# A change to a kernel

A Trainium2 kernel in Tile for eight cores. Each change is traced through the code before it is run; then its result is given, and at the end why.

## The inputs

From the reference program:

~~~python
D_MODEL = 1024
BATCH = 1
SEQ = 256
DEPTH = 2
GRID_W = 64
CTX_LEN = 256
D_MIX = D_MODEL
NA_HEADS = 8
NA_HEAD_DIM = 64
NA_WIDTH = NA_HEADS * NA_HEAD_DIM
NA_KR = 8
NA_KC = 16
DN_HEAD_DIM = 128
DN_WIDTH = D_MIX - NA_WIDTH
DN_HEADS = DN_WIDTH // DN_HEAD_DIM
DN_CONV = 5
DN_CHUNK = 64
ROPE_THETA = 10000.0
D_FF_DENSE = 2816
N_EXPERTS = 8
TOP_K = 2
D_FF_EXPERT = 3584
N_DENSE = (DEPTH + 1) // 2
N_MOE = DEPTH // 2
DEEPNORM_ALPHA = (2.0 * DEPTH) ** 0.25
DEEPNORM_BETA = (8.0 * DEPTH) ** -0.25
P_IN = 3 * NA_WIDTH + 4 * DN_WIDTH + 4 * DN_HEADS
LN_EPS = 1e-5
RMS_EPS = 1e-6
kernel_name = 'hybrid_natten_gdn_moe_diffusion_block'
_drawn_inputs = setup_float32
def setup_float32(seed: int = 0) -> dict:
    key = jax.random.key(0)
    ks = jax.random.split(key, 32)
    f32 = jnp.float32
    D = D_MODEL
    def nrm(k, shape, s):
        return jax.random.normal(k, shape, f32) * s
    dt = jnp.exp(jax.random.uniform(ks[9], (DEPTH, 2, DN_HEADS), f32, math.log(1e-3), math.log(1e-1)))
    return {
        'x': nrm(ks[0], (BATCH, SEQ, D), 1.0),
        'c': nrm(ks[1], (BATCH, D), 1.0),
        'ctx': nrm(ks[2], (BATCH, CTX_LEN, D), 1.0),
        'c_ctx': nrm(ks[3], (D,), 1.0),
        'w_mod': nrm(ks[4], (DEPTH, D, 6 * D), 0.5 * D ** -0.5),
        'b_mod': nrm(ks[5], (DEPTH, 6 * D), 0.02),
        'w_in': nrm(ks[6], (DEPTH, D, P_IN), D ** -0.5),
        'dn_conv_w': nrm(ks[7], (DEPTH, DN_CONV, 3 * DN_WIDTH), DN_CONV ** -0.5),
        'dn_a_log': jnp.log(jax.random.uniform(ks[8], (DEPTH, 2, DN_HEADS), f32, 1.0, 16.0)),
        'dn_dt_bias': dt + jnp.log(-jnp.expm1(-dt)),
        'dn_norm_g': 1.0 + nrm(ks[10], (DEPTH, DN_HEAD_DIM), 0.02),
        'na_rpb': nrm(ks[11], (DEPTH, NA_HEADS, 2 * NA_KR - 1, 2 * NA_KC - 1), 0.1),
        'na_out_g': 1.0 + nrm(ks[12], (DEPTH, NA_WIDTH), 0.02),
        'w_out': nrm(ks[13], (DEPTH, D_MIX, D), DEEPNORM_BETA * D_MIX ** -0.5),
        'ln1_g': 1.0 + nrm(ks[14], (DEPTH, D), 0.02),
        'ln1_b': nrm(ks[15], (DEPTH, D), 0.02),
        'ln2_g': 1.0 + nrm(ks[16], (DEPTH, D), 0.02),
        'ln2_b': nrm(ks[17], (DEPTH, D), 0.02),
        'ffn_w_gate': nrm(ks[18], (N_DENSE, D, D_FF_DENSE), D ** -0.5),
        'ffn_w_up': nrm(ks[19], (N_DENSE, D, D_FF_DENSE), D ** -0.5),
        'ffn_w_down': nrm(ks[20], (N_DENSE, D_FF_DENSE, D), DEEPNORM_BETA * D_FF_DENSE ** -0.5),
        'moe_router': nrm(ks[21], (N_MOE, D, N_EXPERTS), D ** -0.5),
        'moe_w_gate': nrm(ks[22], (N_MOE, N_EXPERTS, D, D_FF_EXPERT), D ** -0.5),
        'moe_w_up': nrm(ks[23], (N_MOE, N_EXPERTS, D, D_FF_EXPERT), D ** -0.5),
        'moe_w_down': nrm(ks[24], (N_MOE, N_EXPERTS, D_FF_EXPERT, D), DEEPNORM_BETA * D_FF_EXPERT ** -0.5),
    }
def setup_float32(seed=0):
    import zlib
    import numpy as np
    out = dict(_drawn_inputs(seed))
    spreads = {}
    factors = {'b_mod': 3.564, 'dn_a_log': 4.161, 'dn_norm_g': 44.786, 'na_rpb': 8.0, 'na_out_g': 26.511}
    for name, (base, spread) in spreads.items():
        noise = np.random.default_rng([zlib.crc32(name.encode()), seed]).standard_normal(out[name].shape)
        drawn = base * np.exp(spread * noise) if base else spread * noise
        out[name] = __import__('jax').numpy.asarray(drawn.astype(out[name].dtype))
    for name, factor in factors.items():
        out[name] = (out[name] * factor).astype(out[name].dtype)
    return out
def setup_inputs():
    return {k: jnp.asarray(v).astype(jnp.bfloat16) for k, v in setup_float32(0).items()}
~~~

## The kernel

This version passes the check below. Parts that the changes do not touch are left out, as marked.

~~~python
import math
from contextlib import ExitStack
import ml_dtypes
import numpy as np
import concourse.bass as bass
import concourse.tile as tile
from concourse import mybir
BF = mybir.dt.bfloat16
F32 = mybir.dt.float32
AF = mybir.ActivationFunctionType
OP = mybir.AluOpType
AX = mybir.AxisListType
RG = [list(range(8))]
C8 = ("core_a", "core_b", "hbm")
ALPHA = 4.0 ** 0.25
# ... lines 16 to 27 left out
def _consts():
    i = np.arange(128)
    ident = np.eye(128)
# ... lines 31 to 42 left out
    iota = np.tile(np.arange(256)[None, :], (128, 1))
    cb = np.concatenate([ident, ones, flip, mrev, low, iota], 1).astype(ml_dtypes.bfloat16)
# ... lines 45 to 72 left out
def _body(nc, tc, ins, outs, es):
    pid = nc.partition_id()
    d = pid % 2
    h = pid // 2
    V, S, G, T = nc.vector, nc.scalar, nc.gpsimd, nc.tensor
    dma = nc.sync.dma_start
# ... lines 79 to 83 left out
    cp = es.enter_context(tc.sbuf_pool(name="cp", bufs=1))
    mm = es.enter_context(tc.sbuf_pool(name="mm", bufs=1))
    pp = es.enter_context(tc.psum_pool(name="pp", bufs=8))
    KB8 = 8192
    WB = 13 * KB8
    def M(name, shape, dt, off):
        return mm.tile(shape, dt, name=name, tag=name, offset=off)
    class Arena:
        def __init__(self, base, end):
            self.cur, self.end = base, end
        def tile(self, shape, dt, name=None, tag=None):
            n = int(np.prod(shape[1:])) * (2 if dt == BF else 4)
            off = self.cur
            self.cur += (n + 31) // 32 * 32
            assert self.cur <= self.end, (name, self.cur, self.end)
            return M(name, shape, dt, off)
    NOSYNC = mybir.DependencyInfo(mybir.DependencyClass.NoSync, mybir.DependencyReason.DATA)
    def after(inst, *on):
        for o in on:
            tc.add_manual_dep(inst.ins, o.ins.name, NOSYNC, reason="order on the engine")
        return inst
    EXPLN, EXPTANH, SILU = "natural_log_exp_and_others", "exp_and_others", "silu_and_others"
# ... lines 106 to 108 left out
    def gate(inst, on):
        if on is not None:
            tc.add_manual_dep(inst.ins, on.ins.name, SYNC, reason="order of loads")
        return inst
    def ps(shape, dt=F32, tag="a", bufs=4):
        return pp.tile(shape, dt, name="ps" + tag, tag=tag, bufs=bufs)
    def pn(shape, dt=F32):
        return ps(shape, dt, "n", 2)
    def warm(rhs, n):
        p = ps([128, 512], F32, "n", 2)
        for _ in range(n):
            T.matmul(p[:, 0:rhs.shape[1]], ident, rhs, start=True, stop=True)
    def pz_(shape, dt=F32):
        return ps(shape, dt, "b", 2)
    def xchg(out, in_, **pat):
        xchgs([out[:]], [(out[:], in_[:])], **pat)
# ... lines 125 to 131 left out
    def xchg2(pairs, **pat):
        with tc.collective(replica_groups=RG, shared_outs=[o for o, _ in pairs], sems=len(pairs)) as cc:
            incs = [cc.remote_dma_broadcast_einops(o, i, remote_sem=r, **pat) for r, (o, i) in zip(cc.sems, pairs)]
            for r, (o, _), n in zip(cc.sems, pairs, incs):
                cc.wait_inc(r, n, acquire=[o])
    wmp = [None, None]
    cv = cp.tile([128, 2, 8], BF, name="cv")
    dma(out=cv[:, 0, :], in_=ins["c_ctx"][:].rearrange("(k p) -> p k", p=128))
    dma(out=cv[:, 1, :], in_=ins["c"][0].rearrange("(k p) -> p k", p=128))
    cb = cp.tile([128, 1024], BF, name="cb")
# ... lines 142 to 144 left out
    ident = cb[:, 0:128]
# ... lines 146 to 148 left out
    low, iota = cb[:, 640:768], cb[:, 768:1024]
    m16T, m16N, moff = cd[:, 1024:1152], cd[:, 1152:1280], cd[:, 1280:1408]
    incl = cf[:, 0:128]
    identf, onesf, iota8 = cg[:, 0:128], cg[:, 128:256], cg[:, 256:264]
# ... lines 153 to 157 left out
    e6, e5, e46, one = (ct[:, k:k + 1] for k in range(4))
# ... lines 159 to 164 left out
    def load_wmod(l, half, on=None):
        wl = wmB if half else wmA
        src = ins["w_mod"][l].rearrange("(k p) f -> p k f", p=128)
        wl[l] = M(f"wm{'AB'[half]}{l}", [128, 8, 512 if half else 256], BF, half * 4096)
        gate(dma(out=wl[l][:], in_=src[:, :, bass.ds(2048 + pid * 512, 512) if half else bass.ds(pid * 256, 256)]), on)
    bm = cp.tile([128, 2, 6], BF, name="bm")
    def load_bmod(half):
        for l in range(2):
            src = ins["b_mod"][l, bass.ds(2048 + pid * 512, 512) if half else bass.ds(pid * 256, 256)]
            dma(out=bm[:, l, 2:6] if half else bm[:, l, 0:2], in_=src.rearrange("(m p) -> p m", p=128))
    load_wmod(0, 0)
    load_bmod(0)
    dma(out=cb[:, 0:128], in_=cb_d[:, 0:128])
    modA = [cp.tile([128, 8, 4], F32, name=f"modA{l}") for l in range(2)]
    modB = [cp.tile([128, 8, 8], F32, name=f"modB{l}") for l in range(2)]
    scv = cp.tile([128, 8, 2], BF, name="scv")
    th0 = cp.tile([128, 2, 8], F32, name="th0")
    th_ = S.activation(th0[:], cv[:], AF.Tanh, scale=0.5)
    t60 = actset(EXPLN, th_)
    V.scalar_tensor_tensor(scv[:].rearrange("p k v -> p v k"), th0[:], 1.0, cv[:], OP.add, OP.mult)
    msnd = {}
    def mod_mm(l, half):
        n, wl, o = (4, wmB, 2) if half else (2, wmA, 0)
        p = pz_([128, n, 2])
# ... lines 189 to 191 left out
        snd = cp.tile([128, 2 * n], F32, name=f"msnd{l}{half}")
        msnd[l, half] = snd
        return V.scalar_tensor_tensor(snd[:].rearrange("p (m v) -> p m v", v=2), p[:], 0.5,
                                      bm[:, l, o:o + n].unsqueeze(2).to_broadcast([128, n, 2]), OP.mult, OP.add)
    def mod_x(l, half):
        xchg((modB if half else modA)[l], msnd[l, half], repeat="R p c -> S p R c")
    def mv(l, j):
        t, o = (modA[l], j) if j < 2 else (modB[l], j - 2)
        return t[:].rearrange("p r (m v) -> p (r m) v", v=2)[:, 8 * o:8 * o + 8, :]
    xar = Arena(WB + 50 * 1024, WB + 63 * 1024)
    xn_ = xar.tile([128, 4, 1024], BF, name="xnat")
    dma(out=xn_[:, 0:2, :], in_=ins["ctx"][0].rearrange("(t p) f -> p t f", p=128))
    xo_ = xar.tile([64, 1024], BF, name="xonat")
    def load_small_w(l, eng, on=None):
        w = {}
        ld = lambda **kw: gate(eng.dma_start(**kw), on)
        w["cv"] = cp.tile([128, 3, 5], BF, name=f"wcv{l}")
        cvs = ins["dn_conv_w"][l].rearrange("j c -> c j")
        for g in (1, 0, 2):
            ld(out=w["cv"][:, g, :], in_=cvs[bass.ds(512 * g + h * 128, 128), :], allow_slow_non_contiguous=True)
        w["da"] = cp.tile([128, 2], BF, name=f"wda{l}")
        for q, nm in enumerate(("dn_dt_bias", "dn_a_log")):
            s_ = ins[nm][l].rearrange("a b -> (a b)")[bass.ds(d * 4 + h, 1)]
            ld(out=w["da"][:, q:q + 1], in_=bass.AP(tensor=s_.tensor, offset=s_.offset, ap=[[0, 128], [1, 1]]))
        w["rp"] = cp.tile([128, 2, 256], BF, name=f"wrp{l}")
        rt = ins["na_rpb"]
        for qt in range(2):
            for rr in range(2):
                r = 2 * qt + rr
                off = l * 465 + (7 - r) * 31 + 15 - 63
                ld(out=w["rp"][rr * 64:(rr + 1) * 64, qt, :].rearrange("p (a b) -> p a b", a=4),
                   in_=bass.AP(tensor=rt[0].tensor, offset=off, ap=[[1, 64], [31, 4], [1, 64]]))
        return w
    def load_in_w(l, w, soff, on=None, first=False):
        ld = lambda **kw: gate(dma(**kw), on)
        src = ins["w_in"][l].rearrange("(k p) f -> p k f", p=128)
        w["dn"] = M(f"wdn{l}", [128, 8, 384], BF, soff)
        w["vba"] = cp.tile([128, 8, 80], BF, name="wvba", tag="wvba")
        w["qk"] = M(f"wqk{l}", [128, 8, 128], BF, soff + 6144)
        def dn(g):
            ld(out=w["dn"][:, :, g * 128:(g + 1) * 128], in_=src[:, :, bass.ds(1536 + 512 * g + h * 128, 128)])
        dn(1)
        ld(out=w["vba"][:, :, 64:80], in_=src[:, :, 3584:3600])
        ld(out=w["vba"][:, :, 0:64], in_=src[:, :, bass.ds(1024 + pid * 64, 64)])
        if first:
            ld(out=cf[:], in_=cf_d[bass.ds(d * 128, 128), :])
        dn(0)
        dn(2)
        if first:
            ld(out=cd[:], in_=cd_d[bass.ds(d * 128, 128), :])
            ld(out=cg[:], in_=cg_d[:])
            ld(out=xo_[0:32, :], in_=ins["ctx"][0][bass.ds(pid * 32, 32), :])
            ld(out=xo_[32:64, :], in_=ins["x"][0][bass.ds(pid * 32, 32), :])
            ld(out=cb[:, 128:], in_=cb_d[:, 128:])
        ld(out=w["qk"][:, :, 0:64], in_=src[:, :, bass.ds(pid * 64, 64)])
        ld(out=w["qk"][:, :, 64:128], in_=src[:, :, bass.ds(512 + pid * 64, 64)])
    def load_out_w(l, w, zoff, ooff, on=None):
        ld = lambda **kw: gate(dma(**kw), on)
        src = ins["w_in"][l].rearrange("(k p) f -> p k f", p=128)
        w["z"] = M(f"wz{l}", [128, 8, 512], BF, zoff)
        ld(out=w["z"][:], in_=src[:, :, 3072:3584])
        w["o"] = M(f"wo{l}", [128, 8, 1024], BF, ooff)
        for q in range(2):
            ld(out=w["o"][:, 4 * q:4 * q + 4, :],
               in_=ins["w_out"][l][512 * q:512 * q + 512, :].rearrange("(r p) f -> p r f", p=128))
    w0 = load_small_w(0, G)
    w1 = {}
    dma(out=xn_[:, 2:4, :], in_=ins["x"][0].rearrange("(t p) f -> p t f", p=128))
    msnd0 = mod_mm(0, 0)
    mod_x(0, 0)
    load_in_w(0, w0, 4 * KB8, msnd0, True)
    vec = {}
    for nm in ("ln1_g", "ln1_b", "ln2_g", "ln2_b"):
        vec[nm] = cp.tile([128, 2, 8], BF, name="v" + nm)
    vec["dng"] = cp.tile([128, 2], BF, name="vdng")
    vec["nag"] = cp.tile([128, 2, 4], BF, name="vnag")
    dngf = cp.tile([128, 2], F32, name="dngf")
    rtr = cp.tile([128, 8, 8], BF, name="rtr")
    fw = {}
    def load_later(on):
        ld = lambda **kw: gate(dma(**kw), on)
        ld(out=vec["dng"][:], in_=ins["dn_norm_g"][:, :].rearrange("l p -> p l"), allow_slow_non_contiguous=True)
        load_wmod(0, 1, on)
        load_bmod(1)
        load_out_w(0, w0, 5 * KB8, 6 * KB8, on)
        for nm in ("ln1_g", "ln1_b", "ln2_g", "ln2_b"):
            for l in range(2):
                ld(out=vec[nm][:, l, :], in_=ins[nm][l].rearrange("(k p) -> p k", p=128), allow_slow_non_contiguous=True)
        for l in range(2):
            ld(out=vec["nag"][:, l, :], in_=ins["na_out_g"][l].rearrange("(r p) -> p r", p=128), allow_slow_non_contiguous=True)
        ld(out=rtr[:], in_=ins["moe_router"][0].rearrange("(k p) e -> p k e", p=128))
        for q, nm in enumerate(("gate", "up")):
            fw[nm] = M("f" + nm, [128, 8, 352], BF, (8 + q) * KB8)
            ld(out=fw[nm][:], in_=ins["ffn_w_" + nm][0].rearrange("(k p) f -> p k f", p=128))
# ... lines 286 to 291 stand in the diff
        E = V
        i_ = E.tensor_copy(wcf[:], w["cv"][:].rearrange("p g j -> p (g j)"))
        if on is not None:
            gate(i_, on)
        dg = M(f"dg{l}", [128, 15, 128], BF, WB + 74 * 1024)
        for q in range(15):
            E.tensor_scalar(dg[:, q, :], ident, wcf[:, q:q + 1], None, OP.mult)
        dgs.append(dg)
    def make_rp(w):
        G.tensor_tensor(w["rp"][:], w["rp"][:], mrev.unsqueeze(1).to_broadcast([128, 2, 256]), OP.add)
    ET_ = mybir.EngineType
    pe_order = lambda: tc.manual_schedule(engines={ET_.PE})
    es1 = ExitStack()
    es1.enter_context(pe_order())
    pxs = [ps([128, 2, 512], BF) for k2 in range(4)]
    for t in range(4):
        for k in range(8):
            T.transpose(pxs[k // 2][:, k % 2, t * 128:(t + 1) * 128], xn_[:, t, k * 128:(k + 1) * 128], ident)
    warm(xn_[:, 0, 0:512], 4)
    sc1p = cp.tile([128, 8, 2], F32, name="sc1p")
    g0 = V.tensor_scalar(sc1p[:], mv(0, 1), 1.0, None, OP.add)
    load_later(g0)
    hT = M("hT0", [128, 8, 512], BF, 3 * KB8)
    for k in range(8):
        for v in range(2):
            src = pxs[k // 2][:, k % 2, v * 256:(v + 1) * 256]
            dst = hT[:, k, v * 256:(v + 1) * 256]
            if v or k % 4 == 3:
                hev = V.tensor_scalar(dst, src, sc1p[:, k, v:v + 1], mv(0, 0)[:, k, v:v + 1], OP.mult, OP.add)
            else:
                S.activation(dst, src, AF.Identity, scale=sc1p[:, k, v:v + 1], bias=mv(0, 0)[:, k, v:v + 1])
    xoT = cp.tile([128, 8, 64], F32, name="xoT")
    hown = cp.tile([128, 8, 64], BF, name="hown")
    tmpo = xar.tile([128, 8, 64], F32, name="tmpo")
    def b32(ap):
        return ap.unsqueeze(3).to_broadcast([128, 8, 2, 32])
    def v4(t):
        return t[:].rearrange("p k (v t) -> p k v t", v=2)
    def own_tokens():
        p = pn([128, 8, 64], BF)
        for k in range(8):
            T.transpose(p[:, k, :], xo_[:, k * 128:(k + 1) * 128], cb[0:64, 0:64])
        V.tensor_copy(xoT[:], p[:])
        G.tensor_tensor(v4(tmpo), v4(xoT), b32(sc1p[:]), OP.mult)
        G.tensor_tensor(v4(hown), v4(tmpo), b32(mv(0, 0)), OP.add)
    dbg = DEBUG or {}
    def dump(name, ap):
        if name in dbg:
            shp = list(ap.shape)
            t = nc.dram_tensor("dbg_" + name, shp, ap.dtype, kind="ExternalOutput")
            nc.sync.dma_start(out=t[tuple(slice(None) for _ in shp)], in_=ap)
    dump("hT", hT[:])
    def mixer(l, w, rhs_all, rhs_lat, lhs_tile, h_own, hook, tset, xres, extra):
        nW = 64 if l == 0 else 32
        early = Arena(WB, WB + 13 * 1024)
        pool = Arena(WB + 13 * 1024, WB + 74 * 1024)
        late = Arena(WB, WB + 13 * 1024)
        nd = lambda nm, shape, dt=BF: pool.tile(shape, dt, name=f"{nm}_{l}")
        ne = lambda nm, shape, dt=BF: early.tile(shape, dt, name=f"{nm}_{l}")
        nl = lambda nm, shape, dt=BF: late.tile(shape, dt, name=f"{nm}_{l}")
        two = lambda nm, shape, dt: [nd(nm + "a", shape, dt), nd(nm + "b", shape, dt)]
# ... lines 353 to 359 left out
        bc = lambda m: m.unsqueeze(1).to_broadcast([128, 4, 128])
# ... lines 361 to 366 left out
        def proj(g):
            p = ps([128, 512])
# ... lines 369 to 376 left out
            for v in (1, 0):
                e_ = (V.tensor_copy if v else S.copy)(pad[:, g, v, 2:258], p[:, v * 256:(v + 1) * 256])
                ev = e_ if v else ev
            return ev if g == 1 else e_
        pe_ = proj(1)
        pv = pz_([128, 4, 80])
# ... lines 383 to 387 left out
        e_ = proj(2)
        bg = nd("bg", [128, 2, 2, 2], F32)
        ba5 = ba[:].rearrange("p (v c) w e -> p v c w e", v=2)
        for c in range(2):
            V.tensor_copy(bg[:, :, c, :].unsqueeze(2).unsqueeze(4),
                          ba5[:, :, bass.ds(d * (1 - 2 * c) + c, 1), :, bass.ds(d * 4 + h, 1)])
        bgf = bg[:].rearrange("p v c w -> p (v c) w")
        daf = nd("daf", [128, 2], F32)
        after(V.tensor_copy(daf[:], w["da"][:]), pe_)
        nea = nd("nea", [128, 1], F32)
        after(S.activation(nea[:], daf[:, 1:2], AF.Exp), tset)
        xg = nd("xg", [128, 4], F32)
        V.tensor_scalar(xg[:], bgf[:, :, 1], daf[:, 0:1], None, OP.add)
# ... lines 401 to 403 left out
        after(S.activation(ex[:], ex[:], AF.Exp, scale=-1.0), tset)
        lnx = nd("lnx", [128, 2, 4], F32)
        ln_ = after(S.activation(lnx[:], ex[:], AF.Ln, bias=one), tset)
        beta = nd("beta", [128, 4], F32)
        S.activation(beta[:], lnx[:, 0, :], AF.Exp, scale=-1.0)
# ... lines 409 to 435 left out
        for v in (1, 0):
            uf = us[v][:].rearrange("p s g c -> p (s g c)")
            for c in range(2):
# ... lines 439 to 443 left out
                pf = p[:].rearrange("p g c -> p (g c)")
                th.append(after(S.activation(thts[c][:], pf, AF.Tanh, scale=0.5), t0))
                V.scalar_tensor_tensor(uf[:, bass.ds(c * 384 + d * (384 * (1 - 2 * c)), 384)], thts[c][:], 1.0, pf, OP.add, OP.mult)
            if v == 0:
                t6 = actset(EXPLN, *th)
# ... lines 449 to 540 left out
        def ptr(jn):
            v, qt = jobs[jn]
            nk, pb = (4 if v else 2), pbs[jn % 2]
            pt = pn([128, 4, 128], BF)
# ... lines 545 to 624 left out
        tiles = {}
# ... lines 626 to 673 left out
        xchg(nar, nas, rearrange="R p S f -> S p R f")
# ... lines 675 to 737 left out
        xchg(dnr, dns, rearrange="R p S f -> S p R f")
        def wout(half, rhs):
            py = [ps([128, 4, nW]) for _ in range(2)] if half else [ps([128, 8, nW])]
# ... lines 741 to 768 left out
        py = wout(1, dnn)
        late2.mark, late2.t6, late2.dl, late2.na = late.mark, late.t6, late.dl, late.na
# ... lines 771 to 773 left out
    def resid_ln(l, nW, xres, py, gate, tset, pool, u, A, B, out, fused=False, lo=False):
        nv = nW // 32
        zd = BF if lo else F32
        zs = pool.tile([128, 8, 2, nW], BF, name="zs" + u)
        z0 = pool.tile([128, 8, nW], F32, name="z" + u)
        r4 = lambda a: a.rearrange("p k (v t) -> p k v t", v=nv)
        z = zs[:, :, 0, :] if lo else z0[:]
        p = ps([128, 2, nW])
        k1 = 0
        for y in py:
            n, k0 = y.shape[1], k1
            k1 += n
            ks = slice(k0, k1)
            V.tensor_tensor(r4(z0[:, ks]), r4(y), gate[:, ks].unsqueeze(3).to_broadcast([128, n, nv, 32]), OP.mult)
            if fused:
                V.tensor_tensor(z[:, ks], xres[:, ks], z0[:, ks], OP.add)
            else:
                V.scalar_tensor_tensor(z[:, ks], xres[:, ks], ALPHA, z0[:, ks], OP.mult, OP.add)
            if not lo:
                V.tensor_copy(zs[:, ks, 0, :], z[:, ks])
            S.activation(zs[:, ks, 1, :], z[:, ks], AF.Square)
            for k in range(k0, k1):
                T.matmul(p[:], onesn[1024][:], zs[:, k, :, :], start=(k == 0), stop=(k == 7))
        mu = pool.tile([128, nW], zd, name="mu" + u)
        rs = pool.tile([128, nW], zd, name="rs" + u)
        st = pool.tile([128, 2, nW], F32, name="st" + u)
        S.activation(st[:, 0, :], p[:, 0, :], AF.Square)
        V.tensor_copy(mu[:], p[:, 0, :])
        V.tensor_tensor(st[:, 1, :], p[:, 1, :], st[:, 0, :], OP.subtract)
        V.tensor_scalar(st[:, 1, :], st[:, 1, :], 0.0, None, OP.max)
        after(S.activation(st[:, 1, :], st[:, 1, :], AF.Ln, bias=e5), tset)
        pool.last = S.activation(rs[:], st[:, 1, :], AF.Exp, scale=-0.5)
        u1 = pool.tile([128, 8, nW], zd, name="u1" + u)
        u2 = pool.tile([128, 8, nW], zd, name="u2" + u)
        V.tensor_tensor(u1[:], z, bw(mu[:], nW), OP.subtract)
        V.tensor_tensor(u2[:], u1[:], A, OP.mult)
        u3 = pool.tile([128, 8, nW], zd, name="u3" + u)
        V.tensor_tensor(u3[:], u2[:], bw(rs[:], nW), OP.mult)
        h_ = V.tensor_tensor(out[:], u3[:], B, OP.add)
        return u1, bw(rs[:], nW), h_
    def expand(src, nW, dt, nm):
        t = cp.tile([128, 8, nW], dt, name=nm, tag="e" + nm[-1])
        nv = nW // 32
        V.tensor_copy(t[:].rearrange("p k (v t) -> p k v t", v=nv), src.unsqueeze(3).to_broadcast([128, 8, nv, 32]))
        return t[:]
    def coefs(lm, jsh, jsc, gname, bname, lv, pool, nm):
        a = pool.tile([128, 8, 2], F32, name=nm + "a")
        b = pool.tile([128, 8, 2], F32, name=nm + "b")
        s1 = pool.tile([128, 8, 2], F32, name=nm + "s")
        V.tensor_scalar(s1[:], mv(lm, jsc), 1.0, None, OP.add)
        gv = vec[gname][:, lv, :].unsqueeze(2).to_broadcast([128, 8, 2])
        bv = vec[bname][:, lv, :].unsqueeze(2).to_broadcast([128, 8, 2])
        V.tensor_tensor(a[:], s1[:], gv, OP.mult)
        V.tensor_tensor(s1[:], s1[:], bv, OP.mult)
        V.tensor_tensor(b[:], s1[:], mv(lm, jsh), OP.add)
        if lv:
            return expand(a[:, :, 1:2], 32, F32, nm + "A"), expand(b[:, :, 1:2], 32, F32, nm + "B")
        return expand(a[:], 64, BF, nm + "A"), expand(b[:], 64, BF, nm + "B")
    def affine_x(out, z, l, pre, nW, pool, E=None):
# ... lines 833 to 835 left out
        i_ = E.tensor_tensor(out[:], z[0][:], vec[pre + "_g"][:, l, :].unsqueeze(2).to_broadcast([128, 8, nW]), OP.mult)
        after(i_, z[2])
        E.tensor_tensor(t[:], out[:], z[1], OP.mult)
        return E.tensor_tensor(out[:], t[:], vec[pre + "_b"][:, l, :].unsqueeze(2).to_broadcast([128, 8, nW]), OP.add)
    def hook0(e_):
        load_wmod(1, 0, e_)
        load_wmod(1, 1, e_)
        w1.update(load_small_w(1, nc.sync, e_))
# ... lines 844 to 846 left out
    py, xa, late = mixer(0, w0, lambda k: hT[:, k, :], None, lambda k, ti: hT[:, k, ti * 128:(ti + 1) * 128],
                         lambda k: hown[:, k, :], hook0, t60, xoT[:], extra)
    load_in_w(1, w1, 2 * KB8, late.mark)
    ca = cp
    h2 = cp.tile([128, 8, 64], BF, name="h2", tag="th")
    A1, B1 = coefs(0, 3, 4, "ln1_g", "ln1_b", 0, ca, "cA")
    z = resid_ln(0, 64, xa[:], [p[:] for p in py], mv(0, 2), late.t6, late, "m0", A1, B1, h2, fused=True, lo=True)
    far = Arena(WB + 24 * 1024, WB + 58 * 1024)
    hg = M("hg", [128, 8, 8, 64], BF, WB)
    hgv = lambda t, v: t[:].rearrange("p r k (v t) -> p r k v t", v=2)[:, :, :, v] if len(t.shape) == 4 else t[:].rearrange("p k (v t) -> p k v t", v=2)[:, :, v]
    xchg2([(hgv(hg, v), hgv(h2, v)) for v in range(2)], repeat="R p k f -> S p R k f")
    x1 = cp.tile([128, 8, 64], F32, name="x1", tag="tx")
    x1_ = affine_x(x1, z, 0, "ln1", 64, late)
    dump("x1", x1[:])
    warm(h2[:].rearrange("p k t -> p (k t)"), 5)
    t_ = actset(SILU, late.last)
    act = far.tile([128, 3, 512], BF, name="act")
    tfs = [far.tile([128, 512], F32, name=f"tf{q}") for q in range(2)]
    for f in range(3):
        n = 128 if f < 2 else 96
        pg = ps([128, 512]); pu = ps([128, 512])
        if f == 0:
            for v in range(2):
                for k in range(8):
                    T.matmul(pg[0:n, :].rearrange("p (r v t) -> p r v t", v=2, t=32)[:, :, v], fw["gate"][:, k, 0:128], hgv(hg, v)[:, :, k],
                             start=(k == 0), stop=(k == 7))
        else:
            for k in range(8):
                T.matmul(pg[0:n, :], fw["gate"][:, k, f * 128:f * 128 + n], hg[:, :, k, :], start=(k == 0), stop=(k == 7))
# ... lines 876 to 878 left out
        sil = after(S.activation(tf[0:n, :], pg[0:n, :], AF.Silu), t_)
        V.tensor_tensor(act[0:n, f, :], tf[0:n, :], pu[0:n, :], OP.mult)
        if f == 0:
# ... lines 882 to 884 left out
            xchgs([modA[1][:], modB[1][:]], [(modA[1][:], msnd[1, 0][:]), (modB[1][:], msnd[1, 1][:])], repeat="R p c -> S p R c")
            make_dg(1, w1, sil)
            make_rp(w1)
        if f == 1:
            load_out_w(1, w1, 4 * KB8, 11 * KB8, sil)
            A2, B2 = coefs(1, 0, 1, "ln2_g", "ln2_b", 0, ca, "cB")
    t6 = actset(EXPLN, sil)
    FP = [4, 2, 2]
    fps = [far.tile([128, 8, n, 64], BF, name=f"ffp{q}") for q, n in enumerate(FP)]
    frs = [far.tile([128, 8, n * 64], BF, name=f"ffr{q}") for q, n in enumerate(FP)]
    fq = [(q, m) for q, n in enumerate(FP) for m in range(n)]
    for m in range(8):
        p = ps([128, 512])
# ... lines 898 to 900 left out
        (V.tensor_copy if m % 2 else S.copy)(fps[fq[m][0]][:, :, fq[m][1], :], p[:].rearrange("p (s t) -> p s t", s=8))
    xchg2([(frs[q][:], fp_flat(fps[q])[:]) for q in range(3)], rearrange="R p S f -> S p R f")
    warm(cb[:, 0:512], 4)
    pf = [ps([128, n * 64]) for n in FP]
    for q in range(3):
        for r in range(8):
            T.matmul(pf[q][:], ident, frs[q][:, r, :], start=(r == 0), stop=(r == 7))
    far = Arena(WB, WB + 17 * 1024)
    hown1 = cp.tile([128, 8, 64], BF, name="hown1", tag="th")
    z = resid_ln(0, 64, x1[:], [p[:].rearrange("p (k t) -> p k t", t=64) for p in pf], mv(0, 5), t6, far, "f0", A2, B2, hown1, lo=True)
    mw = {}
    spots = [0, 1, 5, 6, 7, 8, 9, 10, 2, 3, 4] + [19, 20, 20.875, 21.75] + [11, 12]
    def mload(i, on=None):
        e, q = divmod(i, 3)
        off = int(spots[i % 17] * KB8)
        if q == 2:
            t = M(f"mw{i}", [128, 4, 1024], BF, off)
            G.memset(t[0:64, 3, :], 0.0)
            src = ins["moe_w_down"][0, e]
            gate(dma(out=t[:, 0:3, :], in_=src[0:384, :].rearrange("(k p) f -> p k f", p=128)), on)
            gate(dma(out=t[64:128, 3, :], in_=src[384:448, :]), on)
            mw[i] = t
            return
        else:
            t = M(f"mw{i}", [128, 8, 448], BF, off)
            src = ins["moe_w_up" if q else "moe_w_gate"][0, e].rearrange("(k p) f -> p k f", p=128)
        gate(dma(out=t[:], in_=src), on)
        mw[i] = t
    hT1 = M("hT1", [128, 8, 2, 8, 32], BF, 3 * KB8)
    ho4 = hown1[:].rearrange("p k (v t) -> p k v t", v=2)
    warm(hown1[:].rearrange("p k t -> p (k t)"), 8)
    xchg2([(hT1[:, :, v], ho4[:, :, v]) for v in (1, 0)], repeat="R p k f -> S p k R f")
    x2 = cp.tile([128, 8, 64], F32, name="x2", tag="tx")
    affine_x(x2, z, 0, "ln2", 64, far)
    dump("x2", x2[:])
# ... lines 936 to 941 stand in the diff
    py, xa, late = mixer(1, w1, lambda k: hT1f[:, k, :], lambda k: hT1f[:, k, 256:512],
                     lambda k, ti: hT1f[:, k, ti * 128:(ti + 1) * 128], lambda k: hown1[:, k, 32:64], hook1, far.last,
                         x2[:, :, 32:64], [])
    mload(8, late.na)
    for i in (10, 9, 11):
        mload(i, late.dl)
# ... lines 948 to 960 stand in the diff
    warm(h2b[:].rearrange("p k t -> p (k t)"), 12)
    pl = ps([128, 2, 8])
    for c in range(2):
        for k in range(8):
            T.matmul(pl[:, c, :], hg2f[:, k, c * 128:(c + 1) * 128], rtr[:, k, :], start=(k == 0), stop=(k == 7))
    lg = ep.tile([128, 2, 8], F32, name="lg")
    lg_ = V.tensor_copy(lg[:], pl[:])
    for i in range(12, 17):
        mload(i, lg_)
    hn = ep.tile([128, 2, 8, 128], BF, name="hn")
    for c in range(2):
        p = ps([128, 8, 128], BF)
        for k in range(8):
            T.transpose(p[:, k, :], hg2f[:, k, c * 128:(c + 1) * 128], ident)
        S.copy(hn[:, c], p[:])
    m8 = ep.tile([128, 2, 8], F32, name="m8")
    ix = ep.tile([128, 2, 8], mybir.dt.uint32, name="ix")
    for c in range(2):
        V.max_with_indices(m8[:, c, :], ix[:, c, :], lg[:, c, :])
    ixf = ep.tile([128, 2, 2], F32, name="ixf")
    V.tensor_copy(ixf[:], ix[:, :, 0:2])
    oh = ep.tile([128, 2, 2, 2, 8], BF, name="oh")
    i8 = iota8.unsqueeze(1).to_broadcast([128, 4, 8])
    xb = ixf[:].rearrange("p c j -> p (c j)").unsqueeze(2).to_broadcast([128, 4, 8])
    for q, op in enumerate((OP.is_equal, OP.is_gt)):
        V.tensor_tensor(oh[:, q].rearrange("p c j e -> p (c j) e"), i8, xb, op)
    sl_ = ep.tile([128, 2, 2, 8], BF, name="sel")
    V.tensor_tensor(sl_[:], oh[:, :, :, 0, :], oh[:, :, :, 1, :], OP.add)
    pq = ps([128, 6, 8])
    def acc(out, terms):
        for n_, (a_, b_) in enumerate(terms):
            T.matmul(out, a_, b_, start=(n_ == 0), stop=(n_ == len(terms) - 1))
    s0_, s1_, c0_, c1_ = (sl_[:, q, c, :] for q in range(2) for c in range(2))
    acc(pq[:, 2, :], [(onesb, s0_), (onesb, s1_)])
    acc(pq[:, 3, :], [(onesb, c0_), (onesb, c1_)])
    acc(pq[:, 4, :], [(low, s0_)])
    acc(pq[:, 5, :], [(low, s1_), (onesb, s0_)])
    acc(pq[:, 0, :], [(low, s0_), (onesb, c0_), (onesb, c1_)])
    acc(pq[:, 1, :], [(low, s1_), (onesb, s0_), (onesb, c0_), (onesb, c1_)])
    cnt = ep.tile([128, 2, 8], mybir.dt.int32, name="cnt")
    V.tensor_scalar(cnt[:, 0, :], pq[:, 2, :], 40.0, None, OP.max)
    sf = ep.tile([128, 2, 8], F32, name="sf")
    V.tensor_copy(sf[:], sl_[:, 0])
    posl = ep.tile([128, 2, 8], F32, name="posl")
    cl_ = V.tensor_copy(posl[:], pq[:, 4:6, :])
    V.tensor_copy(cnt[:, 1, :], pq[:, 3, :])
    cwhy = "token counts: 256 tokens choose two experts each, each expert at most once"
    _, wreg = nc.values_load_multi_w_load_instructions(cnt[0:1, 0, :], engines=[ET_.PE, ET_.Activation, ET_.DVE],
                                                       min_val=40, max_val=256, skip_runtime_bounds_check_because=cwhy)
    _, oreg = nc.values_load_multi_w_load_instructions(cnt[0:1, 1, :], engines=[ET_.Pool], min_val=0, max_val=512,
# ... lines 1011 to 1016 stand in the diff
    rV = [V.shape_register(e) for e in range(8)]
    so = ep.tile([128, 2, 2, 8], F32, name="so")
    slot = ep.tile([128, 2, 2, 2], F32, name="slot")
    so_ = after(V.tensor_tensor(so[:], pq[:, 0:2, :].unsqueeze(2).to_broadcast([128, 2, 2, 8]), oh[:, 0], OP.mult), cl_)
    Pj = ep.tile([128, 2, 2, 512], BF, name="Pj")
    Pm = M("Pm", [128, 2, 512], BF, int(22.75 * KB8))
    PT = ep.tile([128, 4, 256], BF, name="PT")
    gsl = ep.tile([128, 4], F32, name="gsl")
    df = ep.tile([128, 2, 2], F32, name="df")
    gh = ep.tile([128, 2, 2, 2], BF, name="gh")
    def combine(e, on):
        if e == 2:
            after(V.tensor_reduce(slot[:, 0], so[:], AX.X, OP.add), on)
            after(V.tensor_scalar(slot[:, 1], slot[:, 0], -256.0, None, OP.add), on)
        if 2 <= e < 6:
            c, j = divmod(e - 2, 2)
            for hf in range(2):
                after(V.tensor_scalar(Pj[:, j, c, hf * 256:(hf + 1) * 256], iota, slot[:, hf, c, j:j + 1], None,
                                      OP.is_equal), on)
        if e in (3, 5):
            c = e // 4
# ... lines 1038 to 1045 stand in the diff
        if e == 6:
            combine_mm()
    def combine_mm():
        pg_ = ps([128, 4, 2])
        for b_ in range(4):
            n_ = 0
            for c in range(2):
                for j in range(2):
                    T.matmul(pg_[:, b_, :], Pj[:, j, c, b_ * 128:(b_ + 1) * 128], gh[:, c, j, :], start=(n_ == 0), stop=(n_ == 3))
                    n_ += 1
        V.tensor_reduce(gsl[:], pg_[:], AX.X, OP.add)
        ppt = ps([128, 4, 2, 128], BF)
        for b_ in range(4):
# ... lines 1059 to 1064 stand in the diff
    Pes = [M(f"Pe{i}", [128, 2, 256], BF, (11 + i) * KB8 + 7168) for i in range(2)]
    stg = [ep.tile([128, 8, 256], BF, name=f"stg{i}") for i in range(2)]
    fpx = ep.tile([128, 8, FW], BF, name="fpx")
    sls = [tp.tile([128, 2, 256], BF, name=f"sl{i}") for i in range(2)]
    uls = [tp.tile([128, 2, 256], BF, name=f"ul{i}") for i in range(2)]
    for t in sls + uls + stg:
        gate(G.memset(t[:], 0.0), lg_)
# ... lines 1072 to 1081 stand in the diff
        for k2 in range(4):
            p = pn([128, 2, 256])
            for j in range(2):
                for c in range(2):
                    T.matmul(p[:, j, :].shape_from_register(rT[e]), hn[:, c, 2 * k2 + j, :],
                             Pe[:, c, :].shape_from_register(rT[e]), start=(c == 0), stop=(c == 1))
            dst = hs[:, 2 * k2:2 * k2 + 2, :]
            if k2 % 2:
                lastV[0] = V.tensor_copy(dst.shape_from_register(rV[e]), p[:].shape_from_register(rV[e]))
            else:
                lastS[0] = S.activation(dst.shape_from_register(rS[e]), p[:].shape_from_register(rS[e]), AF.Copy)
# ... lines 1093 to 1098 stand in the diff
                for j in range(2):
                    f = 2 * f2 + j
                    for k in range(8):
                        T.matmul(p[:, j, :].shape_from_register(rT[e]), w_[:, k, FO[f]:FO[f] + 128],
                                 hs[:, k, :].shape_from_register(rT[e]), start=(k == 0), stop=(k == 7))
                if w_ is wg:
                    yield
            sl, ul = sls[f2], uls[f2]
            last.sil = after(S.activation(sl[:].shape_from_register(rS[e]), pg[:].shape_from_register(rS[e]), AF.Silu), tS)
            V.tensor_copy(ul[:].shape_from_register(rV[e]), pu[:].shape_from_register(rV[e]))
            last.mul = V.tensor_tensor(mact[:, 2 * f2:2 * f2 + 2, :], sl[:], ul[:], OP.mult)
            yield
    def down(e):
        wd, mact, st = mw[3 * e + 2], macts[e % 2], stg[e % 2]
        for m2 in range(4):
            p = pz_([128, 2, 256])
            for j in range(2):
                for f in range(4):
# ... lines 1117 to 1128 stand in the diff
        for i in range(17 + 3 * e, min(20 + 3 * e, 24)):
            mload(i)
    class last:
        pass
    def run(*gens):
# ... lines 1134 to 1142 stand in the diff
        if e < 6:
            run(down(e - 1), dispatch(e + 2))
        else:
            run(down(e - 1))
        combine(e, last.mul)
    run(down(7))
    sil = last.sil
    t6 = actset(EXPLN, sil)
# ... lines 1151 to 1189 stand in the diff
        self.ap = ap
    def __getitem__(self, k):
        return self.ap
def fp_flat(t):
    return _View(t[:].rearrange("p s k t -> p s (k t)"))
def _re(pf, n):
    return _View(pf[:].rearrange("p (k t) -> p k t", t=n))
~~~

## The check

Each version is built for the chip and then run in the instruction-level simulator with its race detector on. The run must end, and the outputs must be finite and agree with the reference within bounds. A version can fail by a data race, a semaphore race, a deadlock, NaN or inf, wrong values, a read of memory that it has not written, or a refusal by the build. The simulator fills memory that was never written with NaN and refuses most reads of bytes that still belong to an earlier tile. Tile gives a tile its slot at its first write; tiles of one tag take their slots in the order in which the code first writes them, while other ready work may be reordered; a deadlock over slots is found when the kernel is built.

## Change 1, to the kernel above

~~~diff
--- before.py
+++ after.py
@@ -286,6 +286,11 @@
         fw["down"] = M("fdown", [128, 3, 1024], BF, 10 * KB8)
         ld(out=fw["down"][:, 0:2, :], in_=ins["ffn_w_down"][0][0:256, :].rearrange("(k p) f -> p k f", p=128))
         ld(out=fw["down"][0:96, 2, :], in_=ins["ffn_w_down"][0][256:352, :])
+    lnr = M("lnr", [128, 2, 128], BF, 7 * KB8 + 7168)
+    def load_rows(on):
+        for q, nm in enumerate(("ln2_g", "ln2_b")):
+            s_ = ins[nm][1][bass.ds(pid * 128, 128)]
+            gate(dma(out=lnr[:, q, :], in_=bass.AP(tensor=s_.tensor, offset=s_.offset, ap=[[0, 128], [1, 128]])), on)
     dgs = []
     def make_dg(l, w, on=None):
         wcf = cp.tile([128, 15], F32, name=f"wcf{l}")
@@ -936,6 +941,7 @@
     A3, B3 = coefs(1, 3, 4, "ln1_g", "ln1_b", 1, ca, "cC")
     hT1f = hT1[:].rearrange("p k v r t -> p k (v r t)")
     def hook1(e_):
+        load_rows(e_)
         for i in range(8):
             mload(i, e_)
     es1.enter_context(pe_order())
@@ -948,13 +954,14 @@
     h2b = cp.tile([128, 8, 32], BF, name="h2b")
     z = resid_ln(1, 32, xa[:], [p[:] for p in py], mv(1, 2)[:, :, 1:2], late.t6, late, "m1", A3, B3, h2b, fused=True)
     es1.close()
-    A4, B4 = (expand(vec[nm][:, 1, :].unsqueeze(2), 32, F32, q) for nm, q in (("ln2_g", "tailA"), ("ln2_b", "tailB")))
     ep = Arena(WB, WB + 6 * KB8)
-    hg2 = ep.tile([128, 8, 8, 32], BF, name="hg2")
-    xchg(hg2, h2b, repeat="R p k f -> S p R k f" if False else "R p k f -> S p k R f")
+    hg2 = M("hg2", [128, 8, 8, 32], BF, WB + 74 * 1024)
+    xchg(hg2, h2b, repeat="R p k f -> S p k R f")
     x3 = cp.tile([128, 8, 32], F32, name="x3")
     ax_ = affine_x(x3, z, 1, "ln1", 32, late)
     dump("x3", x3[:])
+    x3r = M("x3r", [128, 8, 32], F32, KB8 + 7168)
+    xchg(x3r, x3, rearrange="R p S f -> S p R f")
     hg2f = hg2[:].rearrange("p k r t -> p k (r t)")
     tS = actset(SILU, late.last)
     es1.enter_context(pe_order())
@@ -1011,6 +1018,8 @@
                                                        skip_runtime_bounds_check_because=cwhy)
     _, o7 = nc.values_load_multi_w_load_instructions(cnt[0:1, 1, 7:8], engines=[ET_.DVE], min_val=256, max_val=512,
                                                      skip_runtime_bounds_check_because=cwhy)
+    _, o7s = nc.values_load_multi_w_load_instructions(cnt[0:1, 1, 7:8], engines=[ET_.Activation], min_val=256, max_val=512,
+                                                      skip_runtime_bounds_check_because=cwhy)
     FW = 768
     rT = [T.shape_register(e) for e in range(8)]
     rS = [S.shape_register(e) for e in range(8)]
@@ -1038,8 +1047,10 @@
             after(V.tensor_tensor(Pm[:, c], Pj[:, 0, c], Pj[:, 1, c], OP.add), on)
         if e == 2:
             after(V.tensor_tensor(df[:, :, 0], m8[:, :, 0], m8[:, :, 1], OP.subtract), on)
-            after(S.activation(df[:, :, 0], df[:, :, 0], AF.Tanh, scale=0.5), tS)
-            V.tensor_scalar(df[:, :, 1], df[:, :, 0], -0.5, 0.5, OP.mult, OP.add)
+        if e == 3:
+            after(S.activation(df[:, :, 0], df[:, :, 0], AF.Tanh, scale=0.5), tS, last.sil)
+        if e == 4:
+            after(V.tensor_scalar(df[:, :, 1], df[:, :, 0], -0.5, 0.5, OP.mult, OP.add), on)
             V.tensor_scalar(df[:, :, 0], df[:, :, 0], 0.5, 0.5, OP.mult, OP.add)
             V.tensor_copy(gh[:, :, :, 0], df[:])
             V.tensor_tensor(gh[:, :, :, 1], df[:], gh[:, :, :, 0], OP.subtract)
@@ -1059,6 +1070,16 @@
             for c in range(2):
                 T.transpose(ppt[:, b_, c, :], Pm[:, c, b_ * 128:(b_ + 1) * 128], ident)
         S.copy(PT[:], ppt[:].rearrange("p b c t -> p b (c t)"))
+        gcol = ep.tile([128, 1], F32, name="gcol")
+        V.tensor_copy(gcol[:], modB[1][:].rearrange("p r (m v) -> p (r m) v", v=2)[:, bass.ds(24 + pid, 1), 1])
+        px = ps([128, 3, 128])
+        T.matmul(px[:, 2, :], gcol[:].to_broadcast([128, 128]), identf, start=True, stop=True)
+        for c in range(2):
+            T.matmul(px[:, c, :], x3r[:, 4 * c:4 * c + 4, :].rearrange("p r t -> p (r t)"), identf, start=True, stop=True)
+        V.tensor_copy(grow[:], px[:, 2, :])
+        V.tensor_scalar(x3n[:], px[:, 0:2, :], ALPHA, None, OP.mult)
+    grow = M("grow", [128, 128], F32, 7 * KB8 + 7680)
+    x3n = M("x3n", [128, 2, 128], F32, 10 * KB8 + 7168)
     tp = Arena(WB, WB + 4 * 1024)
     macts = [ep.tile([128, 4, 256], BF, name=f"mact{i}") for i in range(2)]
     hss = [ep.tile([128, 8, 256], BF, name=f"hs{i}") for i in range(2)]
@@ -1072,10 +1093,12 @@
     FO = [0, 128, 256, 320]
     lastS, lastV = [None], [None]
     order = lambda i, l_: after(i, l_[0]) if l_[0] is not None and hasattr(i, "ins") else i
+    def make_pe(e):
+        for c in range(2):
+            lastV[0] = order(V.tensor_scalar(Pes[e % 2][:, c, :], iota, posl[:, c, e:e + 1], sf[:, c, e:e + 1],
+                                             OP.is_equal, OP.mult), lastV)
     def dispatch(e):
         Pe, hs = Pes[e % 2], hss[e % 2]
-        for c in range(2):
-            order(V.tensor_scalar(Pe[:, c, :], iota, posl[:, c, e:e + 1], sf[:, c, e:e + 1], OP.is_equal, OP.mult), lastV)
         T.move_shape([rT[e]], [[(1, wreg[e])]])
         for E_, r_, l_ in ((S, rS, lastS), (V, rV, lastV)):
             order(E_.move_shape([r_[e]], [[(1, wreg[e]), (256, 2)]]), l_)
@@ -1093,6 +1116,8 @@
             yield
     def gate_up(e):
         wg, wu, mact, hs = mw[3 * e], mw[3 * e + 1], macts[e % 2], hss[e % 2]
+        if e < 6:
+            make_pe(e + 2)
         for f2 in range(2):
             pg = ps([128, 2, 256]); pu = ps([128, 2, 256])
             for w_, p in ((wg, pg), (wu, pu)):
@@ -1117,12 +1142,13 @@
                     T.matmul(p[:, j, :].shape_from_register(rT[e]), wd[:, f, (2 * m2 + j) * 128:(2 * m2 + j + 1) * 128],
                              mact[:, f, :].shape_from_register(rT[e]), start=(f == 0), stop=(f == 3))
             dst = st[:, 2 * m2:2 * m2 + 2, :]
-            if m2 == 3:
+            if e == 7:
+                V.tensor_copy(fpx[:, 2 * m2, bass.ds(o7[0], 256)], p[:, 0, :])
+                S.copy(fpx[:, 2 * m2 + 1, bass.ds(o7s[0], 256)], p[:, 1, :])
+            elif m2 == 3:
                 V.tensor_copy(dst.shape_from_register(rV[e]), p[:].shape_from_register(rV[e]))
             else:
                 S.activation(dst.shape_from_register(rS[e]), p[:].shape_from_register(rS[e]), AF.Copy)
-            if e == 7 and m2 % 2:
-                V.tensor_copy(fpx[:, 2 * m2 - 2:2 * m2 + 2, bass.ds(o7[0], 256)], st[:, 2 * m2 - 2:2 * m2 + 2, :])
             yield
         if e < 7:
             G.tensor_copy(fpx[:, :, bass.ds(oreg[e], 256)], st[:])
@@ -1134,9 +1160,15 @@
         gens = list(gens)
         while gens:
             gens = [g_ for g_ in gens if next(g_, gens) is not gens]
+    def pair(a, b):
+        for g_ in (a, b, a, b, a, b, b, a):
+            next(g_)
+        run(a, b)
+    make_pe(0)
+    make_pe(1)
     run(dispatch(0))
-    run(gate_up(0), dispatch(1))
-    run(gate_up(1), dispatch(2))
+    pair(gate_up(0), dispatch(1))
+    pair(gate_up(1), dispatch(2))
     run(down(0), dispatch(3))
     for e in range(2, 8):
         run(gate_up(e))
@@ -1151,39 +1183,42 @@
     tp = Arena(WB, WB + 12 * 1024)
     frm = [tp.tile([128, 8, 256], BF, name=f"frm{q}") for q in range(2)]
     xchg2([(frm[q][:], fpx[:, :, 256 * q:256 * q + 256]) for q in range(2)], rearrange="R p S f -> S p R f")
-    warm(cb[:, 0:512], 10)
-    ysb = tp.tile([128, 512], BF, name="ysb")
+    warm(cb[:, 0:512], 5)
     yn = tp.tile([128, 4, 128], BF, name="yn")
-    py = ps([128, 256])
+    py = [ps([128, 128]) for _ in range(2)]
     for q in range(2):
-        pf = ps([128, 256])
-        for r in range(8):
-            T.matmul(pf[:], ident, frm[q][:, r, :], start=(r == 0), stop=(r == 7))
-        S.copy(ysb[:, q * 256:q * 256 + 128], pf[:, 0:128])
-        V.tensor_copy(ysb[:, q * 256 + 128:q * 256 + 256], pf[:, 128:256])
-        pt = pz_([128, 2, 128], BF)
+        pt = pz_([128, 2, 128])
         for b_ in range(2):
-            T.transpose(pt[:, b_, :], ysb[:, (2 * q + b_) * 128:(2 * q + b_ + 1) * 128], ident)
-        V.tensor_tensor(yn[:, 2 * q:2 * q + 2], pt[:], gsl[:, 2 * q:2 * q + 2].unsqueeze(2).to_broadcast([128, 2, 128]), OP.mult)
+            for r in range(8):
+                T.matmul(pt[:, b_, :], frm[q][:, r, b_ * 128:(b_ + 1) * 128], ident, start=(r == 0), stop=(r == 7))
+        for b_ in range(2):
+            V.scalar_tensor_tensor(yn[:, 2 * q + b_, :], pt[:, b_, :], gsl[:, 2 * q + b_:2 * q + b_ + 1], grow[:], OP.mult, OP.mult)
     for b_ in range(4):
-        T.matmul(py[:], yn[:, b_, :], PT[:, b_, :], start=(b_ == 0), stop=(b_ == 3))
-    yo = tp.tile([128, 8, 32], F32, name="yo")
-    V.tensor_copy(yo[:], py[:].rearrange("p (s t) -> p s t", s=8))
-    yr = cp.tile([128, 8, 32], F32, name="yr")
-    xchg(yr, yo, rearrange="R p S f -> S p R f")
+        for c in range(2):
+            T.matmul(py[c][:], PT[:, b_, c * 128:(c + 1) * 128], yn[:, b_, :], start=(b_ == 0), stop=(b_ == 3))
     ep = Arena(WB + 12 * 1024, WB + 6 * KB8)
-    xo = ep.tile([128, 8, 32], BF, name="xo")
-    resid_ln(1, 32, x3[:], [yr[:]], mv(1, 5)[:, :, 1:2], t6, ep, "f1", A4, B4, xo)
-    pt = [ps([32, 4, 128], BF) for _ in range(2)]
-    for k in range(8):
-        T.transpose(pt[k // 4][:, k % 4, :], xo[:, k, :], ident)
-    on = ep.tile([32, 1024], BF, name="on")
-    for q in range(2):
-        (V.tensor_copy if q else S.copy)(on[:, q * 512:(q + 1) * 512], pt[q][:].rearrange("p a b -> p (a b)"))
-    og = [ep.tile([32, 8, 512], BF, name=f"og{q}") for q in range(2)]
-    xchg2([(og[q][:], on[:, q * 512:(q + 1) * 512]) for q in range(2)], repeat="R p f -> S p R f")
-    for q in range(2):
-        dma(out=outs[0][0].rearrange("(r p) f -> p r f", p=32)[:, :, q * 512:(q + 1) * 512], in_=og[q][:])
+    zt = ep.tile([128, 2, 128], F32, name="zt")
+    bs = ep.tile([128, 2, 6], F32, name="bs")
+    bsr = cp.tile([128, 2, 8, 6], F32, name="bsr")
+    for c in range(2):
+        V.tensor_tensor(zt[:, c, :], py[c][:], x3n[:, c, :], OP.add)
+        bs_ = V.bn_stats(bs[:, c, :], zt[:, c, :])
+    xchg(bsr, bs, repeat="R p c f -> S p c R f")
+    mvr = ep.tile([128, 2, 2], F32, name="mvr")
+    ag_ = [V.bn_aggr(mvr[:, c, :], bsr[:, c].rearrange("p r f -> p (r f)")) for c in range(2)]
+    rs = ep.tile([128, 2], F32, name="rsr")
+    after(S.activation(rs[:], mvr[:, :, 1], AF.Ln, bias=e5), t6)
+    S.activation(rs[:], rs[:], AF.Exp, scale=-0.5)
+    u = ep.tile([128, 2, 128], F32, name="ut")
+    on = ep.tile([128, 2, 128], BF, name="on")
+    for c in range(2):
+        after(V.scalar_tensor_tensor(u[:, c, :], zt[:, c, :], mvr[:, c, 0:1], lnr[:, 0, :], OP.subtract, OP.mult), ag_[1])
+    for c in range(2):
+        V.scalar_tensor_tensor(on[:, c, :], u[:, c, :], rs[:, c:c + 1], lnr[:, 1, :], OP.mult, OP.add)
+    og = [ep.tile([128, 8, 128], BF, name=f"og{q}") for q in range(2)]
+    xchg2([(og[c][:], on[:, c, :]) for c in range(2)], repeat="R p f -> S p R f")
+    for c in range(2):
+        dma(out=outs[0][0][c * 128:(c + 1) * 128, :], in_=og[c][:].rearrange("p r f -> p (r f)"))
     es1.close()
 class _View:
     def __init__(self, ap):
~~~

### Trace

1. The diff, in order.
 - `lnr` [128,2,128] BF at 7·KB8+7168, filled by `load_rows`, called in `hook1`.
 - `A4, B4` removed. `hg2` leaves `ep` for `M(...)` at WB+74·1024, with layout p k r t and the repeat pattern swapped.
 - `x3r` [128,8,32] F32 at KB8+7168, filled by an exchange of `x3`.
 - `o7s`: the last offset loaded on Activation.
 - `combine`: the tanh moves to e==3 and the weights to e==4.
 - `combine_mm`: `gcol`, PSUM `px`, `grow` (7·KB8+7680) and `x3n` (10·KB8+7168).
 - `make_pe` split out of `dispatch`; `pair` interleaves the first generators.
 - `down(7)` writes `fpx` straight from PSUM.
 - The tail is token-major: `pt`, `yn`, `py`, `bn_stats`, exchange of `bs`, `bn_aggr`, output.

2. Do the new fixed-offset tiles collide with expert weights? A gate or up tile is 8·448·2 = 7168 bytes; a down tile is 4·1024·2 = 8192. Spot 7 holds i=4 and i=21 (remainders 1 and 0), spot 1 holds i=1 and i=18, and spot 10 holds i=7. All are 7168 bytes, so each leaves a 1024-byte tail. `lnr` is 512 bytes and `grow` 512, ending at 8·KB8 exactly; `x3r` is 8·32·4 = 1024; `x3n` is 2·128·4 = 1024. No weight reaches them.

3. `hg2` at its new place: WB+74·1024 is 22.25·KB8, and 8·8·32·2 = 4096 bytes end at 22.75·KB8, where `Pm` starts. `dg1` had the same base and is last needed by mixer 1. Spot 21.75 holds i=14, a down tile of 8192 bytes spanning 21.75 to 22.75, which overlaps `hg2`. `for i in range(12, 17): mload(i, lg_)` stands before the transposes that read `hg2f` into `hn`. Does that lock? The memset of `mw14` must wait for `hg2` to be released, and that needs the transposes. They need `hg2`, `ident` and a PSUM slot drained by `S.copy(hn[:, c], p[:])`; none of these waits on `mw14`. Ready work may pass the memset, so this is only a delay.

4. What takes the bytes `hg2` gave up? `ep = Arena(WB, WB + 6 * KB8)` starts with `cur` = WB. Before the change the first `ep.tile` was `hg2`, covering WB to WB+4096. Now the first is `lg = ep.tile([128, 2, 8], F32, name="lg")`, 64 bytes, at WB to WB+64. The next is `hn = ep.tile([128, 2, 8, 128], BF, name="hn")`, 2·8·128·2 = 4096 bytes, at WB+64 to WB+4160. Between the new `hg2` line and `lg` the printed lines allocate nothing from `ep`: `x3` is in `cp` and `x3r` is placed by `M`.

5. Who else uses WB to WB+4096? The context line `tp = Arena(WB, WB + 4 * 1024)` is unchanged, and from it come `sls` (two) and `uls` (two), each 2·256·2 = 1024 bytes: `sls[0]` at 0–1024, `sls[1]` at 1024–2048, `uls[0]` at 2048–3072, `uls[1]` at 3072–4096. Formerly these reused `hg2`, dead after the transposes. Now `sls[0]` covers `lg` and the first 960 bytes of `hn`, and the other three lie wholly inside `hn`.

6. Is `hn` dead before they are first written? `for t in sls + uls + stg: gate(G.memset(t[:], 0.0), lg_)` is the first write. `dispatch(e)` reads `hn[:, c, 2 * k2 + j, :]` as the stationary operand for every e. Trips: `run(dispatch(0))` first; dispatch 1 and 2 in `pair`; dispatch(3) beside down(0); then in the e loop `run(down(e - 1), dispatch(e + 2))` for e = 2..5, the last being dispatch(7) with down(4). So `hn` lives until dispatch(7).

7. Could the memsets still go ahead? The four tiles have their own tags with fixed offsets, so they get their place once the earlier holder of those bytes has been released, and a release depends on all accessors of the holder. The memset of `sls[0]` therefore waits for the last matmul of dispatch(7).

8. Does dispatch(7) depend on `sls`? In `gate_up(0)`, f2=0, the Silu writes `sls[0]` and `V.tensor_copy` writes `uls[0]`, then `V.tensor_tensor(mact[...], sl[:], ul[:], OP.mult)` reads both in full. All of these follow the memsets. `down(0)` multiplies by `macts[0]`, and its PE instructions stand before those of dispatch(7) under `es1.enter_context(pe_order())`, which keeps PE in code order.

 Leaving that order aside, data still closes the loop. dispatch(7) rewrites `hss[1]`, which gate_up(5) reads; gate_up(5) fills `pg` and `pu`, whose four tag-"a" slots are drained only through writes into `sls` and `uls`. After gate_up(0) f2=0 and f2=1 hold the four slots, gate_up(1) cannot get one. So dispatch(7) waits for gate_up, gate_up for the memsets, and the memsets for dispatch(7). A cycle with no exit.

9. Does any reordering break it? Moving the memsets earlier does not help, since `hn` and `lg` must be read later; if instead `sls` took its bytes before `hn`, `hn` would wait for the last gate_up, which needs dispatch, which reads `hn`. Both orders lock.

10. The remaining places, briefly.
 - `pair` calls `next` four times on each generator; gate_up yields 4 times and the printed dispatch loop runs 4 trips, so nothing runs dry.
 - `make_pe(e+2)` rewrites `Pes[e%2]` only after dispatch(e) has been emitted.
 - The tanh at e==3 is on S after `last.sil`, and its readers on V at e==4 are tracked by data.
 - `down(7)` reads the whole 256 columns of `p` although the matmul writes only the count; whether columns past the count hold finite old data turns on PSUM history. With the build stopped earlier this is secondary.
 - In the tail, the added matmuls with `frm` stationary and `ident` moving give the summed transpose in fp32. `V.tensor_tensor(zt..., py[c], x3n...)` has one PSUM input; the Trainium skill says a VectorE instruction may take at most one tensor input from PSUM, which is kept.
 - `gcol` is allocated from the old `ep`, since `combine_mm` runs before `ep` is rebound.

11. Weighing: the cycle of steps 4 to 9 does not depend on timing and is met when slots are assigned, before any simulation. The forecast is that the build finds instructions waiting on each other: the memsets of `sls` and `uls` for `hn`, and `hn`'s last readers for `gate_up`.

Verdict before the run: it deadlocks (chance of passing: 5 in 100).

### Result

The version deadlocked.

~~~text
concourse.bass_interp.DeadlockException: Deadlock detected!
Tile mw19_2828 (needed by I-2829, InstDMACopy from kernel.py::932) is waiting for a slot of tag 'mw19' (without tag= or offset=, a tile's tag is its name) of pool 'mm' (bufs=1); live tiles on the bytes of that tag's free slots: mw2_1620.
Tile mw22_2994 (needed by I-2995, InstDMACopy from kernel.py::932) is waiting for a slot of tag 'mw22' (without tag= or offset=, a tile's tag is its name) of pool 'mm' (bufs=1); live tiles on the bytes of that tag's free slots: mw5_1628.
Tile mw20_2988 (needed by I-2989, InstMemset from kernel.py::923) is waiting for a slot of tag 'mw20' (without tag= or offset=, a tile's tag is its name) of pool 'mm' (bufs=1); live tiles on the bytes of that tag's free slots: mw3_1624.
Tile mw23_3159 (needed by I-3160, InstMemset from kernel.py::923) is waiting for a slot of tag 'mw23' (without tag= or offset=, a tile's tag is its name) of pool 'mm' (bufs=1); live tiles on the bytes of that tag's free slots: mw6_1632.
Tile mw21_2992 (needed by I-2993, InstDMACopy from kernel.py::932) is waiting for a slot of tag 'mw21' (without tag= or offset=, a tile's tag is its name) of pool 'mm' (bufs=1); live tiles on the bytes of that tag's free slots: mw4_1626.
Tile sl0_2451 (needed by I-2455, InstMemset from kernel.py::1092) is waiting for a slot of tag 'sl0' (without tag= or offset=, a tile's tag is its name) of pool 'mm' (bufs=1); live tiles on the bytes of that tag's free slots: hn_2333.
Tile sl1_2452 (needed by I-2456, InstMemset from kernel.py::1092) is waiting for a slot of tag 'sl1' (without tag= or offset=, a tile's tag is its name) of pool 'mm' (bufs=1); live tiles on the bytes of that tag's free slots: hn_2333.
Tile ul0_2453 (needed by I-2457, InstMemset from kernel.py::1092) is waiting for a slot of tag 'ul0' (without tag= or offset=, a tile's tag is its name) of pool 'mm' (bufs=1); live tiles on the bytes of that tag's free slots: hn_2333.
[cut]
~~~

## Trying a fix

Steps 4 to 9 found this. The sl0, sl1 and ul0 lines name hn_2333: hn at WB+64 lies under those memsets. The lines for mw19 to mw23 name weights mw2 to mw6, whose expert work is held up behind them. The message is cut. Starting `ep` at WB+4096 restores the gap that hg2 left.

~~~diff
--- before.py
+++ after.py
@@ -955,5 +955,5 @@
     z = resid_ln(1, 32, xa[:], [p[:] for p in py], mv(1, 2)[:, :, 1:2], late.t6, late, "m1", A3, B3, h2b, fused=True)
     es1.close()
-    ep = Arena(WB, WB + 6 * KB8)
+    ep = Arena(WB + 4 * 1024, WB + 6 * KB8)
     hg2 = M("hg2", [128, 8, 8, 32], BF, WB + 74 * 1024)
     xchg(hg2, h2b, repeat="R p k f -> S p k R f")
~~~

The scratch tiles at WB to WB+4096 no longer meet lg or hn, so their memsets need nothing from dispatch(7). The printed ep tiles, gcol included, need 43904 of the 45056 bytes left. The risk is a fault hidden so far: down(7) reads all 256 columns of p from PSUM although its matmuls write only the count, and the simulator may refuse the rest. That weighs noticeably. Chance of passing: 62 in 100.

The patched version read memory that it had not written, or went out of bounds.

~~~text
concourse.bass_interp.WorkerFailure: Worker process crashed during simulation: 2 (exit code 1)
Worker 2 raised RuntimeError: Attempt to read data for psum tensor psb_3758 (id: 261) accessed memory that's potentially conflicting with
- psb_2053 (line 114, id: 142)
~~~

### A second try, on top of the first

The first fault is gone: the simulation runs, and a fault that the deadlock hid now shows. The message says that a read of psb_3758 meets bytes of psb_2053. The first is likely a `p` of `down(7)`, from tag "b" of `pz_`. There the change replaced the staged copy by `V.tensor_copy(fpx[...], p[:, 0, :])` and `S.copy(fpx[...], p[:, 1, :])`, which read 256 columns. The matmuls write only `shape_from_register(rT[e])` columns, which is the count, at least 40. Earlier experts also wrote only their counts, so the columns beyond stayed with psb_2053, the older tile. Every column must be written before the read. A memset of `p` before the matmuls of e == 7 supplies that and keeps the direct copies; restoring the staging would undo the aim. The printed tail fills each column of pt and py that it reads, so neither repeats the slip.

~~~diff
--- before.py
+++ after.py
@@ -1138,4 +1138,6 @@
         for m2 in range(4):
             p = pz_([128, 2, 256])
+            if e == 7:
+                V.memset(p[:], 0.0)
             for j in range(2):
                 for f in range(4):
~~~

The memset gives all 512 columns of `p` to the new tile, and the first matmul of each half overwrites its counted columns, so both copies read written, finite data. The zeros past the count land in fpx from column 512 on, outside the exchange, since the counts sum to 512. The added PSUM write comes before the matmuls by data. The token-major tail has not been reached yet and remains the main risk. Chance of passing: 72 in 100.

The patched version passed the check.

The run confirms both patches together: the build is ordered, and the token-major tail, first reached here, passes; the patched version was not run on a chip. The first patch removes the deadlock. The memset only quiets the check: without it old PSUM values would land in `fpx` from column 512 on, and the exchange does not take those columns. The direct copies of `down(7)` stay. Given up are 4096 bytes at the head of `ep` and four VectorE memsets, one for each `p` of `down(7)`.

## Why change 1 failed

The message and the code give the first rule: a tile at a fixed offset gets its bytes only once the live tile on them is released. Before the change `hg2` filled the bytes that `tp` takes again, and its last printed readers are the transposes into `hn`, so the memsets had nothing to wait for in any `dispatch`.

The first try's run gives the second rule: a read of PSUM must touch only bytes that the new tile itself has written. A matmul with `shape_from_register` writes only the counted columns, and the rest of the slot still belongs to the tile before. Before the change every printed PSUM copy in `down` was cut to the count too, and the full read for `fpx` went through `stg`, which a memset had filled.

On a chip. The build stops while the instructions are being ordered, so no program exists and nothing reaches a chip.

The trace in hindsight. The forecast was right. Steps 4 to 8 decided it.

Step 1 is false at "the repeat pattern swapped": the old line's `if False` always took the else branch, so the pattern was already "R p k f -> S p k R f".

Step 2 asks about expert weights; read wider, its "No weight reaches them" does not hold: `lnr` begins at 7·KB8+7168 = 64512, and `wo0`, placed by `load_out_w(0, w0, 5 * KB8, 6 * KB8, on)`, is 8·1024·2 = 16384 bytes from 6·KB8 to 8·KB8, so it covers those bytes. The expert-weight arithmetic itself holds.

Step 9's alternative order, with `sls` placed before `hn`, was not run. Step 10 left the columns of `p` past the count in `down(7)` open and called them secondary. They fit the fault that the first try's run met once the deadlock was gone, and the patched version, which writes them, passed. The values there do not reach the output: the offset and the count of the last expert sum to 512, and the exchange takes only columns 0 to 511 of `fpx`.

To carry over. When a tile leaves a bump arena, recompute the offsets of the tiles allocated after it, and compare their last reads with the first writes of every other arena laid on the same bytes. When a staged copy is dropped, check that the direct read touches only what was written.
